# A change to a kernel

A Trainium2 kernel in raw Bass. Each change is traced through the code before it is run; then its result is given, and at the end why.

## The inputs

From the reference program:

~~~python
D_MODEL = 1024
BATCH = 1
SEQ = 512
DEPTH = 2
N_BRANCHES = 4
BRANCH_WIDTH = D_MODEL // 4
HEAD_DIM = 64
N_HEADS = BRANCH_WIDTH // HEAD_DIM
HGRN_CHUNK = 64
IDX_HEADS = 8
IDX_DIM = 32
TOPK_MAX = 256
Q_BLOCK = 128
ROPE_THETA = 10000.0
RWKV_W_LORA = 32
RWKV_A_LORA = 32
RWKV_V_LORA = 32
RWKV_G_LORA = 64
RWKV_COLS = 3 * BRANCH_WIDTH + RWKV_W_LORA + RWKV_A_LORA + RWKV_G_LORA
D_FF = 4 * D_MODEL
NORM_EPS = 1e-6
RWKV_GN_EPS = 64e-5
MASK_VALUE = -1e30
COL_SIZES = (
    BRANCH_WIDTH, BRANCH_WIDTH, BRANCH_WIDTH, BRANCH_WIDTH,
    BRANCH_WIDTH, BRANCH_WIDTH, BRANCH_WIDTH,
    IDX_HEADS * IDX_DIM, IDX_DIM, IDX_HEADS,
    RWKV_COLS,
    BRANCH_WIDTH, BRANCH_WIDTH, BRANCH_WIDTH, N_HEADS,
    N_BRANCHES * D_MODEL,
)
IN_COLS = sum(COL_SIZES)
kernel_name = 'hybrid_gated_hgrn2_dsa_rwkv7_fox'
F32 = jnp.float32
_drawn_inputs = setup_inputs
def setup_inputs(seed: int = 0) -> dict:
    key = jax.random.key(seed)
    ks = jax.random.split(key, 32)
    W = BRANCH_WIDTH
    def nrm(k, shape, scale):
        return scale * jax.random.normal(k, shape, F32)
    def gain(k, n):
        return 1.0 + nrm(k, (DEPTH, n), 0.02)
    return {
        'x': nrm(ks[0], (BATCH, SEQ, D_MODEL), 1.0),
        'norm_mix_pre': gain(ks[1], D_MODEL),
        'norm_mix_post': gain(ks[2], D_MODEL),
        'norm_mlp_pre': gain(ks[3], D_MODEL),
        'norm_mlp_post': gain(ks[4], D_MODEL),
        'w_in': nrm(ks[5], (DEPTH, D_MODEL, IN_COLS), D_MODEL ** -0.5),
        'w_branch': nrm(ks[6], (DEPTH, N_BRANCHES, W, D_MODEL), W ** -0.5),
        'w_out': nrm(ks[7], (DEPTH, D_MODEL, D_MODEL), D_MODEL ** -0.5),
        'hgrn_lb_logits': nrm(ks[8], (DEPTH, W), 1.0),
        'hgrn_norm_w': gain(ks[9], HEAD_DIM),
        'fox_f_bias': 2.0 + nrm(ks[10], (DEPTH, N_HEADS), 0.5),
        'rwkv_mu': jax.random.uniform(ks[11], (DEPTH, RWKV_COLS), F32),
        'rwkv_w0': -3.0 + nrm(ks[12], (DEPTH, W), 1.0),
        'rwkv_w2': nrm(ks[13], (DEPTH, RWKV_W_LORA, W), 0.5 * RWKV_W_LORA ** -0.5),
        'rwkv_a0': nrm(ks[14], (DEPTH, W), 0.5),
        'rwkv_a2': nrm(ks[15], (DEPTH, RWKV_A_LORA, W), RWKV_A_LORA ** -0.5),
        'rwkv_g2': nrm(ks[16], (DEPTH, RWKV_G_LORA, W), RWKV_G_LORA ** -0.5),
        'rwkv_k_k': 0.85 + nrm(ks[17], (DEPTH, W), 0.05),
        'rwkv_k_a': 1.0 + nrm(ks[18], (DEPTH, W), 0.05),
        'rwkv_r_k': nrm(ks[19], (DEPTH, N_HEADS, HEAD_DIM), 0.1),
        'rwkv_ln_w': gain(ks[20], W),
        'rwkv_ln_b': nrm(ks[21], (DEPTH, W), 0.02),
        'rwkv_v0': nrm(ks[22], (DEPTH - 1, W), 0.5),
        'rwkv_v1': nrm(ks[23], (DEPTH - 1, W, RWKV_V_LORA), W ** -0.5),
        'rwkv_v2': nrm(ks[24], (DEPTH - 1, RWKV_V_LORA, W), RWKV_V_LORA ** -0.5),
        'w_up': nrm(ks[25], (DEPTH, D_MODEL, D_FF), D_MODEL ** -0.5),
        'w_down': nrm(ks[26], (DEPTH, D_FF, D_MODEL), D_FF ** -0.5),
    }
def setup_inputs(seed=0):
    import zlib
    import numpy as np
    out = dict(_drawn_inputs(seed))
    spreads = {}
    factors = {'norm_mlp_pre': 2.72,
     'norm_mlp_post': 2.907,
     'hgrn_norm_w': 13.517,
     'rwkv_ln_w': 19.107,
     'rwkv_ln_b': 18.539,
     'norm_mix_post': 2.749,
     'fox_f_bias': 5.521,
     'rwkv_r_k': 4.058}
    for name, (base, spread) in spreads.items():
        noise = np.random.default_rng([zlib.crc32(name.encode()), seed]).standard_normal(out[name].shape)
        drawn = base * np.exp(spread * noise) if base else spread * noise
        out[name] = jnp.asarray(drawn.astype(out[name].dtype))
    for name, factor in factors.items():
        out[name] = (out[name] * factor).astype(out[name].dtype)
    return out
~~~

## The kernel

This version passes the check below. Parts that the changes do not touch are left out, as marked.

~~~python
import numpy as np
import concourse.bass as bass
from concourse import mybir
from contextlib import ExitStack
LAYERS, T, D = 2, 512, 1024
P = 128
KT = D // P
W = D // 4
HD = 64
H = W // HD
NT = T // P
FT = W // P
IH, IDIM, TOPK = 8, 32, min(256, T // 4)
QUARTERS = 4
# ... lines 15 to 40 left out
DENSE = [(name, i) + UNIT[name] for name, i0, i1 in ORDER for i in range(i0, i1)]
MLP0 = len(DENSE)
BANK0 = -MLP0 % 4
INDEX = {(n, i): k for k, (n, i, _, _) in enumerate(DENSE)}
TAKEN_BY = {e: [sum(x[3] == e for x in DENSE[:k + 1]) for k in range(MLP0)] for e in ("act", "dve")}
ACT0, DVE0 = TAKEN_BY["act"][-1], TAKEN_BY["dve"][-1]
UNITS = MLP0 + 16 * QUARTERS
# ... lines 48 to 68 left out
SLOT = [slot_of(c) for c in range(CHUNKS)]
# ... lines 70 to 83 left out
def schedule():
    reach, taken, gated = {}, {}, {}
    at = 0
    def place(key, steps, limit):
        nonlocal at
        at = max(at, min(at + steps, END[INDEX[limit]]))
        reach[key], taken[key], gated[key] = at, at - TAKE_LAG, at - GATE_LAG
# ... lines 91 to 93 left out
        at = max(at, end)
# ... lines 95 to 97 left out
    for lv in range(8):
# ... lines 99 to 114 left out
    for i in range(16):
        for n in range(2):
            place(("b_att", i, n), FILL["b_att"][n][i % 2], ("gate1", 3))
            taken[("b_att", i, n)] = held
    all_of("C", ("gate1", 3))
# ... lines 120 to 133 stand in the diff
    for i in range(4):
        place(("d_prep", i), FILL["d_prep"][i], ("gate3", 3))
    taken[("d_prep", 3)] = at
    held = at
    for i in range(16):
        for n in range(2):
            place(("d_att", i, n), FILL["d_att"][n], ("gate3", 3))
            taken[("d_att", i, n)] = held
    all_of("branches", ("branch3", KT - 1))
    all_of("rest", ("out", KT - 1))
# ... lines 144 to 150 stand in the diff
for name, n in (("pre", 8), ("post", 8), ("mpre", 8), ("mpost", 8), ("hgw", 1), ("lb0", 2), ("lb1", 2),
                ("foxb", 1), ("mu", 7), ("w0", 2), ("a0", 2), ("kk", 2), ("ka", 2), ("rk", 2), ("lnw", 2),
# ... lines 153 to 156 left out
PAR = NPAR + 256 + 64 + 256
# ... lines 158 to 164 left out
LEVELS = [2 ** i for i in range(7)]
def constants():
# ... lines 167 to 172 left out
    def rot(dim):
        half, r = dim // 2, j % dim
# ... lines 175 to 204 left out
    def at(self, layer, k):
        return self.handle, layer * self.per_layer + k
    def up(self, times=1):
        self.count += times
        return self.handle, 1
def trunk_kernel(nc, x_in, wproj, wmerge, wrest, par_in, con_in, mask_in, rope_in, out):
# ... lines 211 to 213 left out
    MUL, ADD, SUB = ALU.mult, ALU.add, ALU.subtract
    ctx = ExitStack()
    with ctx:
        def sb(name, shape, dt=f32):
            return ctx.enter_context(nc.sbuf_tensor(name, shape, dt))
# ... lines 219 to 226 left out
        def signal(name, per_layer):
            signals.append(Signal(ctx.enter_context(nc.semaphore(name)), name, per_layer))
            return signals[-1]
        x = sb("x", [P, KT, T])
        hn = [sb(f"hn_{n}", [P, KT, T], f32r) for n in ("hi", "lo")]
        y0 = nc.sbuf_base
# ... lines 233 to 244 left out
        slab = sb("slab", [P, 20, FT * T])
        assert nc.sbuf_base == slab0 + 20 * FT * T * 4
        wx = [nc.alloc_sbuf_tensor_at(f"wx_{n}", [P, 2, CH], dt, offset=slab0 + i * FT * T * 4)
              for n, dt, i in (("hi", f32r, 4), ("lo", f32r, 6), ("raw", f32, 6))]
# ... lines 249 to 254 stand in the diff
        xsq = mix
        u = [nc.alloc_sbuf_tensor_at(f"u_{n}", [P, KT, T], f32r, offset=slab0 + (8 + 4 * i) * FT * T * 4)
             for i, n in enumerate(("hi", "lo"))]
# ... lines 258 to 260 left out
        msk = sb("msk", [P, 2 * len(LEVELS) * P], u8)
        par = sb("par", [P, PAR])
        tmp = sb("tmp", [P, 4, T])
        rstd = sb("rstd", [P, T])
        small = sb("small", [P, T])
        iw = sb("iw", [P, NT, IH])
        st = sb("st", [P, FT, HD])
        lb = sb("lb", [P, 2, FT])
        col = sb("col", [P, 8, 8])
# ... lines 270 to 272 left out
        ps = [ctx.enter_context(nc.psum_tensor(f"bank{i}", [P, 512], f32)) for i in range(8)]
        def S(i, half=None):
            v = slab[:, i, :].rearrange("p (t n) -> p t n", t=FT)
            return v if half is None else v[:, half, :]
        def C(name, lo=0, hi=P, n=P):
            return con[lo:hi, CC[name]:CC[name] + n]
        def pcol(name, i=0, lo=0, hi=P):
            return par[lo:hi, PC[name] + i:PC[name] + i + 1]
# ... lines 281 to 303 stand in the diff
        v2w = par[0:32, NPAR + 320:NPAR + 576]
        once = ctx.enter_context(nc.semaphore("tables_loaded"))
# ... lines 306 to 314 left out
        carrier = ctx.enter_context(nc.semaphore("wait_carrier"))
# ... lines 316 to 320 left out
        dense_done = signal("dense_done", UNITS)
        w_hi_done = signal("weights_hi_ready", CHUNKS)
        w_split = signal("weights_split", CHUNKS)
        act_took = signal("act_took_dense", ACT0)
        dve_took = signal("dve_took_dense", DVE0 + 16 * QUARTERS)
        relu_done = signal("relu_ready", 8 * QUARTERS)
        hid_hi = signal("hidden_hi_ready", 8 * QUARTERS)
        dve_step = signal("dve_step", 192)
        act_step = signal("act_step", 9)
        in_sq = signal("entry_squared", 2 * KT)
        entry_added = signal("entry_squares_added", 1)
        o_sq = signal("out_squared", KT + 4)
        d_sq = signal("down_squared", KT + 4)
# ... lines 334 to 413 left out
        c_til = signal("c_operands_ready", 1)
        c_tr = signal("c_transposed", 6)
# ... lines 416 to 427 stand in the diff
        c_uu = signal("c_solution_taken", NT)
        c_y = signal("c_outputs_ready", NT)
        c_yu = signal("c_outputs_taken", NT)
        c_s = signal("c_state_update_ready", NT)
        c_st = signal("c_state_ready", NT + 1)
        c_sum = signal("c_state_summed", NT)
# ... lines 434 to 519 left out
        def _(pe):
# ... lines 521 to 523 left out
            for L in layers():
# ... lines 525 to 547 left out
                def dense(place_):
                    for s_ in range(step[0], REACH[place_]):
                        d = sum(e <= s_ for e in END)
                        name, i, kind, _ = DENSE[d]
                        k = s_ - (END[d - 1] if d else 0)
                        c = CHUNK_OF[d]
                        src = u if name in RAW or name == "out" else hn
                        if k == 0:
                            begin(d)
                        if name == "bs":
                            pe.wait_ge(*h_norm.at(L, k + 1))
                        o_ = bank(d)
                        if kind == "tm":
                            tt = 2 * i + k // 4
                            pair = SLOT[c - i]
                            for k_ in (2 * (k % 4), 2 * (k % 4) + 1):
                                ins = product3(o_[:, (tt % 2) * W:(tt % 2 + 1) * W].rearrange("p (a n) -> p a n", a=2),
                                               [h[:, k_, tt * P:(tt + 1) * P] for h in src],
                                               [w[:, pair:pair + 2, k_ * P:(k_ + 1) * P] for w in wsp], k_ == 0, k_ == KT - 1)
                        elif kind == "br":
                            ins = product3(o_[:, :], weights(c, i % 4 * FT + k), [v[:, int(name[-1]) % 2, k, :] for v in y],
                                           k == 0, k == FT - 1)
                        else:
                            ins = product3(o_[:, :], weights(c, k), [v[:, k, :] for v in src], k == 0, k == KT - 1)
                        if s_ + 1 == END[d]:
                            ins.then_inc(*dense_done.up())
                    step[0] = REACH[place_]
# ... lines 575 to 668 left out
                def lora_out(i_, b):
                    lo = i_ // FT * 32
# ... lines 671 to 683 left out
                k_ = S(1)
                for lv in range(8):
                    dense(("a_level", lv))
                    pe.wait_ge(*a_ops.at(L, lv + 1))
                    for pair in (0, 2):
                        if lv:
                            pe.wait_ge(*a_sc_used.at(L, (lv - 1) * NT + pair + 2))
                        for i in range(4):
                            c, t = pair + i // 2, i % 2
                            cs = slice(c * P, (c + 1) * P)
                            for b in (pair, pair + 1):
                                lo = (b % 2) * HD
# ... lines 696 to 719 left out
                for c in range(NT):
# ... lines 721 to 724 left out
                    for t in range(FT):
                        for h in (2 * t, 2 * t + 1):
                            lo = (h % 2) * HD
# ... lines 728 to 733 left out
                    for h in range(H):
                        lo, t = (h % 2) * HD, h // 2
# ... lines 736 to 763 left out
                for b in range(1, NT):
                    for t in range(2):
                        if n_ix:
                            pe.wait_ge(*b_relu.at(L, n_ix))
                        for j in range(4):
                            lo = j * IDIM
# ... lines 770 to 795 left out
                for t in range(FT):
                    pe.wait_ge(*c_sq.at(L, t + 1))
                    mm(ps[4 + t][:, :], C("blk"), S(5, t), start=True, stop=True).then_inc(*c_ss.up())
                dense(("c_prep", 0))
                for t in range(FT):
# ... lines 801 to 803 left out
                    mm(ps[6 + t][:, :], C("blk"), S(0, t), start=True, stop=True).then_inc(*c_ss.up())
# ... lines 805 to 807 left out
                for src in (8, 5, 14):
                    for half in range(2):
                        if n_tr >= 4:
                            pe.wait_ge(*(c_trv if n_tr % 2 else c_tru).at(L, 1))
                        for cc in range(2):
                            for t in range(FT):
                                ins = pe.transpose(ps[4 + (n_tr + 2) % 4][:, cc * 256 + t * P:cc * 256 + (t + 1) * P],
                                                   S(src)[:, t, (2 * half + cc) * P:(2 * half + cc + 1) * P], C("ident"))
                        ins.then_inc(*c_tr.up())
                        n_tr += 1
                pe.wait_ge(*c_tru.at(L, 2))
# ... lines 819 to 928 stand in the diff
                dense(("c_norm", 0))
                for t in range(FT):
                    pe.wait_ge(*c_csq.at(L, t + 1))
                    if t == 0:
                        pe.wait_ge(*c_st.at(L, NT + 1))
                    mm(ps[6 + t][:, :], C("blk"), S(5, t), start=True, stop=True).then_inc(*c_var.up())
# ... lines 935 to 950 left out
                pe.wait_ge(*act_took.at(L, TAKEN_BY["act"][INDEX[("dv", 1)]]))
# ... lines 952 to 958 left out
                for k in range(KT):
# ... lines 960 to 964 left out
                    for m in range(2):
                        ins = out_rows_of(m, k)
                        if k == KT - 1:
                            ins.then_inc(*dense_done.up())
                for m in (2, 3):
# ... lines 970 to 972 left out
                    ins.then_inc(*dense_done.up())
# ... lines 974 to 1021 left out
                last = QUARTERS - 1
# ... lines 1023 to 1041 left out
        def _(act):
            fn = act.activation
            def link(ins, sig=act_step):
                ins.then_inc(*sig.up())
                act.wait_ge(*sig.at(L, sig.count))
# ... lines 1047 to 1075 left out
            for L in layers():
# ... lines 1077 to 1111 left out
                def take(place_):
                    take_steps(TAKEN_TO[place_], REACH[place_] - TAKE_LAG)
# ... lines 1114 to 1292 left out
                if L:
                    act.wait_ge(*c_vh.at(0, 1))
                    fn(S(11, 0)[0:32, :], ps[5][0:32, :], ACT.Copy).then_inc(*c_vhc.up())
# ... lines 1296 to 1316 left out
                fn(col[:, 3, :], col[:, 4, :], ACT.Exp, scale=-fade).then_inc(*c_exd.up())
                if L == 0:
                    fn(v1st[:, :, :].rearrange("p t n -> p (t n)"), slab[:, 14, :], ACT.Copy)
                take("c_start")
                take(("c_prep", 0))
                tmf = [slab[:, i, :] for i in (1, 2, 4)]
                for n_tr in (0, 2, 4):
# ... lines 1324 to 1347 stand in the diff
                    fn(rhs_[:, :, 1, :], ps[4][:, 0:P].rearrange("p (t v) -> p t v", v=HD), ACT.Copy).then_inc(*c_bu.up())
                    take(("c_out", c, 0))
                    act.wait_ge(*c_u.at(L, c + 1))
                    fn(R_[:, 256:512], ps[5][:, 0:256], ACT.Copy).then_inc(*c_uu.up())
                    take(("c_out", c, 1))
# ... lines 1353 to 1359 stand in the diff
                    fn(S(5, t), S(3, t), ACT.Square).then_inc(*c_csq.up())
                take(("c_norm", 1))
# ... lines 1362 to 1370 left out
                fn(s5, s5, ACT.Ln, bias=C("ones", SM_F, SM_F + H, 1)).then_inc(*d_ln.up())
                take(("d_prep", 0))
                for h in range(H):
                    act.wait_ge(*d_bc.at(L, h + 1))
                    fn(S(14 + h // 2, h % 2), ps[4 + h][:, :], ACT.Copy).then_inc(*d_bcu.up())
# ... lines 1376 to 1380 left out
                def out_taken(m, n=None):
                    cols = slice(0, T) if n is None else HALF[n]
                    act.wait_ge(*(out_half.at(L, m - 3) if n == 0 else dense_done.at(L, outs + m + 1)))
                    if n == 0 and m > 4:
                        act.wait_ge(*added.at(L, m - 4))
                    b_ = ps[(4 + m) % 8][:, cols]
                    if n == 0:
                        fn(mix[:, m, cols], b_, ACT.Copy)
                    fn(tmp[:, m % 4, cols] if m else rstd[:, :], b_, ACT.Square).then_inc(*o_sq.up())
                    if n != 0:
                        fn(mix[:, m, cols], b_, ACT.Copy).then_inc(*act_took.up())
# ... lines 1392 to 1395 left out
                for m in range(4, KT):
                    act.wait_ge(*merged.at(L, 2 * KT + m + 1))
                    fn(u[0][:, m, :], acc[:, m, :], ACT.Copy).then_inc(*m_hi.up())
# ... lines 1399 to 1457 left out
                last = QUARTERS - 1
# ... lines 1459 to 1489 left out
        def _(pool):
            pool.memset(v1st[:, :, :], 0.0).then_inc(cleared, 1)
            for L in layers():
                def lo_pieces(s_):
                    for n in range(4):
                        cs = slice(n * W, (n + 1) * W)
# ... lines 1496 to 1540 left out
        def _(dve):
            tt, ts, stt = dve.tensor_tensor, dve.tensor_scalar, dve.scalar_tensor_tensor
            def link(ins, sig=dve_step):
                ins.then_inc(*sig.up())
                dve.wait_ge(*sig.at(L, sig.count))
# ... lines 1546 to 1565 left out
            dve.tensor_copy(ident_r, C("ident"))
# ... lines 1567 to 1572 left out
            for L in layers():
                def carry_wait():
                    dve.sem_inc(carrier, 1)
# ... lines 1576 to 1609 left out
                def gated(place_):
                    gated_to(GATED_TO[place_])
# ... lines 1612 to 1832 left out
                def top_k(masked, probs):
                    top = {1: col[:, 0, :], 2: col[:, 3, :], 3: col[:, 4, :]}
# ... lines 1835 to 1864 left out
                for t in range(FT):
                    carry_wait()
# ... lines 1867 to 1902 left out
                for t in range(FT):
                    tt(S(0, t), ps[6 + t][:, :], S(14, t), MUL)
# ... lines 1905 to 1964 stand in the diff
                link(ins, c_cen)
                dve.wait_ge(*c_var.at(L, 2))
# ... lines 1967 to 1980 left out
                dve.wait_ge(*dense_done.at(L, INDEX[("branch0", KT - 1)] + 1))
# ... lines 1982 to 1989 left out
                carry_wait()
# ... lines 1991 to 2007 left out
                def gather(total, n, k, sig):
                    return tt(total[:, HALF[n]], total[:, HALF[n]], tmp[:, k, HALF[n]], ADD).then_inc(*sig.up())
# ... lines 2010 to 2080 left out
def pack_weights(inputs):
# ... lines 2082 to 2086 left out
    for l in range(LAYERS):
# ... lines 2088 to 2096 left out
        for n in range(4):
            for i in range(KT):
                cs = slice(P * i, P * (i + 1))
# ... lines 2100 to 2105 left out
def pack_params(inputs):
    par = np.zeros((LAYERS, P, PAR), np.float32)
# ... lines 2108 to 2135 left out
    con, msk, rope = constants()
# ... lines 2137 to 2146 left out
~~~

## The check

Each version is built for the chip and then run in the instruction-level simulator with its race detector on. The run must end, and the outputs must be finite and agree with the reference within bounds. A version can fail by a data race, a semaphore race, a deadlock, NaN or inf, wrong values, a read of memory that it has not written, or a refusal by the build. The simulator fills memory that was never written with NaN and refuses most reads of bytes that still belong to an earlier tile.

## Change 1, to the kernel above

~~~diff
--- before.py
+++ after.py
@@ -120,14 +120,15 @@
     place("c_start", FILL["c_start"], ("gate2", 2))
     for i in range(2):
         place(("c_prep", i), FILL["c_prep"][i], ("gate2", 2))
-    for c in range(NT):
+    for g in range(NT // 2):
         for n in range(2):
-            place(("c_mask", c, n), FILL["c_mask"][n], ("gate2", 2))
+            place(("c_mask", g, n), FILL["c_mask"][n], ("gate2", 2))
         for lv in range(1, 7):
             for n in range(2):
-                place(("c_level", c, lv, n), FILL["c_level"][n], ("gate2", 2))
-        for i in range(3):
-            place(("c_out", c, i), FILL["c_out"][i], ("gate2", 2))
+                place(("c_level", g, lv, n), FILL["c_level"][n], ("gate2", 2))
+        for c in (2 * g, 2 * g + 1):
+            for i in range(4 - c % 2):
+                place(("c_out", c, i), FILL["c_out"][c % 2][i], ("gate2", 2))
     for i in range(2):
         place(("c_norm", i), FILL["c_norm"], ("dv", 1))
     all_of("D", ("gate2", 3))
@@ -144,7 +145,7 @@
     return reach, taken, gated
 TAKE_LAG, GATE_LAG = 4, 2
 FILL = {"a_level": (8, 8, 8, 8, 8, 8, 8, 8), "a_keys": 2, "a_chunk": 2, "a_norm": 4, "b_rope": (8, 4, 4, 3, 3, 3, 3), "b_ix": 1, "b_topk": (5, 6),
-        "b_att": ((1, 1), (1, 0)), "c_start": 4, "c_prep": (16, 13), "c_mask": (1, 3), "c_level": (1, 1), "c_out": (1, 1, 0), "c_norm": 4,
+        "b_att": ((1, 1), (1, 0)), "c_start": 4, "c_prep": (16, 13), "c_mask": (2, 3), "c_level": (2, 2), "c_out": ((1, 1, 2, 2), (1, 1, 0)), "c_norm": 4,
         "d_prep": (20, 10, 5, 5), "d_att": (1, 1)}
 REACH, TAKEN_TO, GATED_TO = schedule()
 PC, _n = {}, 0
@@ -249,6 +250,7 @@
         wy = [nc.alloc_sbuf_tensor_at(f"wy_{n}", [P, 2, CH], dt, offset=y0 + i * 2 * FT * T * 4)
               for n, dt, i in (("hi", f32r, 0), ("lo", f32r, 1), ("raw", f32, 1))]
         extra = (wx, wy)
+        y_f = nc.alloc_sbuf_tensor_at("y_f32", [P, 4, FT * T], f32, offset=y0)
         acc = slab[:, 16:20, :].rearrange("p a (t n) -> p (a t) n", n=T)
         mix = slab[:, 0:4, :].rearrange("p a (t n) -> p (a t) n", n=T)
         cum = [nc.alloc_sbuf_tensor_at(f"cum_{n}", [P, T], f32r, offset=slab0 + (4 * FT + i) * T * 4) for i, n in enumerate(("hi", "lo"))]
@@ -281,23 +283,27 @@
         def gain_col(name, m):
             return npre[:, m:m + 1] if name == "npre" else pcol(name, m)
         def heads(ap):
-            return ap.rearrange("p (h t) -> p h t", h=H)
+            return ap.rearrange("p (h t) -> p h t", t=P)
         def over_heads(ap):
             return ap[:, None, :].to_broadcast([P, H, P])
+        def over_pair(ap):
+            return ap[:, None, :].to_broadcast([P, 2 * H, P])
         def halves(ap, n, half):
             return ap.rearrange("p (b two n) -> p b two n", two=2, n=n)[:, :, half, :]
         def packed(ap, n):
             return ap.rearrange("p (b n) -> p b n", n=n)
-        def level_half(side, k, n, half):
+        def level_half(side, k, n, half, nh=H):
             m = (side * len(LEVELS) + k) * P
             v = halves(msk[:, m:m + P], n, half)
-            return v[:, None, :, :].to_broadcast([P, H, P // (2 * n), n])
+            return v[:, None, :, :].to_broadcast([P, nh, P // (2 * n), n])
         def level(side, k):
             m = (side * len(LEVELS) + k) * P
             return over_heads(msk[:, m:m + P])
         def half(i):
             return slab[:, i // 2, (i % 2) * T:(i % 2 + 1) * T]
-        c_halves = [half(i) for i in (24, 25, 26, 27, 28, 29, 31, 18, 19)]
+        c_lt = [half(24), rstd[:, :]]
+        c_halves = [half(25), half(26), half(27), slab[:, 14, :], y_f[:, 0, :], half(31)]
+        c_pps = [slab[:, 9, :], y_f[:, 2, :]]
         c_pairs = [slab[:, 12, :], slab[:, 13, :]]
         lora = par[:, NPAR:NPAR + 256]
         v1w = par[:, NPAR + 256:NPAR + 320].rearrange("p (t n) -> p t n", t=FT)
@@ -416,12 +422,12 @@
         c_tru = signal("c_transposes_taken_even", 3)
         c_trv = signal("c_transposes_taken_odd", 3)
         c_m = signal("c_pairwise_ready", 6 * NT)
-        c_mu = signal("c_pairwise_masked", 6 * NT)
-        c_x1 = signal("c_inverse_started", NT)
-        c_pp = signal("c_level_product_ready", 6 * NT)
-        c_ppu = signal("c_level_product_masked", 6 * NT)
-        c_xx = signal("c_level_inverse_ready", 11 * NT)
-        c_xxu = signal("c_level_inverse_taken", 11 * NT)
+        c_mu = signal("c_pairwise_masked", 7 * NT)
+        c_x1 = signal("c_inverse_started", NT // 2)
+        c_pp = signal("c_level_product_ready", 6 * NT // 2)
+        c_ppu = signal("c_level_product_masked", 6 * NT // 2)
+        c_xx = signal("c_level_inverse_ready", 11 * NT // 2)
+        c_xxu = signal("c_level_inverse_taken", 11 * NT // 2)
         c_b = signal("c_rhs_ready", NT)
         c_bu = signal("c_rhs_taken", NT)
         c_u = signal("c_solution_ready", NT)
@@ -819,110 +825,133 @@
                 pe.wait_ge(*c_trv.at(L, 2))
                 RT, AA, KK, BB = S(6), S(7), S(8), S(5)
                 tm = [slab[:, i, :].rearrange("p (c n) -> p c n", c=NT) for i in (1, 2, 4)]
-                LTm, MTm, RBm, RKm, X_, XT_, R_, *PPs = c_halves
-                for c in range(NT):
+                MTm, RBm, RKm, X_, XT_, R_ = c_halves
+                def pairwise(c, a_, b_, banks, col0, last=True):
                     cs = slice(c * P, (c + 1) * P)
-                    for i, ops in ((0, ((BB, AA), (KK, AA))), (2, ((BB, RT), (KK, RT))), (4, ((AA, BB),))):
-                        if i == 2:
-                            dense(("c_mask", c, 0))
-                            if c:
-                                pe.wait_ge(*c_yu.at(L, c))
-                                pe.wait_ge(*c_sum.at(L, c))
-                            else:
-                                pe.wait_ge(*c_tru.at(L, 3))
-                                pe.wait_ge(*c_trv.at(L, 3))
-                        if i == 4:
-                            pe.wait_ge(*c_mu.at(L, 6 * c + 2))
-                        for m, (a_, b_) in enumerate(ops):
-                            for t in range(FT):
-                                for side in range(2):
-                                    lo = side * HD
-                                    ins = mm(ps[4 + (i + side) % 4][:, (m * 2 + t) * P:(m * 2 + t + 1) * P],
-                                             a_[lo:lo + HD, t, cs], b_[lo:lo + HD, t, cs], start=True, stop=True)
-                                    if m == len(ops) - 1 and t == FT - 1:
-                                        ins.then_inc(*c_m.up())
-                    dense(("c_mask", c, 1))
-                    pe.wait_ge(*c_mu.at(L, 6 * c + 6))
-                    pe.wait_ge(*c_x1.at(L, c + 1))
+                    for t in range(FT):
+                        for side in range(2):
+                            lo = side * HD
+                            ins = mm(banks[side][:, col0 + t * P:col0 + (t + 1) * P],
+                                     a_[lo:lo + HD, t, cs], b_[lo:lo + HD, t, cs], start=True, stop=True)
+                            if last and t == FT - 1:
+                                ins.then_inc(*c_m.up())
+                for g in range(NT // 2):
+                    c0, c1 = 2 * g, 2 * g + 1
+                    pairwise(c0, BB, AA, (ps[4], ps[5]), 0, False)
+                    pairwise(c0, KK, AA, (ps[4], ps[5]), 256)
+                    dense(("c_mask", g, 0))
+                    if g:
+                        pe.wait_ge(*c_yu.at(L, c0))
+                        pe.wait_ge(*c_sum.at(L, c0))
+                    else:
+                        pe.wait_ge(*c_tru.at(L, 3))
+                        pe.wait_ge(*c_trv.at(L, 3))
+                    pairwise(c0, BB, RT, (ps[6], ps[7]), 0, False)
+                    pairwise(c0, KK, RT, (ps[6], ps[7]), 256)
+                    pe.wait_ge(*c_mu.at(L, 14 * g + 2))
+                    pairwise(c1, BB, AA, (ps[4], ps[5]), 0)
+                    pe.wait_ge(*c_mu.at(L, 14 * g + 4))
+                    pairwise(c0, AA, BB, (ps[6], ps[7]), 0, False)
+                    pairwise(c1, AA, BB, (ps[6], ps[7]), 256)
+                    dense(("c_mask", g, 1))
+                    pe.wait_ge(*c_mu.at(L, 14 * g + 8))
+                    pe.wait_ge(*c_x1.at(L, g + 1))
                     for lv in range(1, 6):
                         if lv > 1:
-                            pe.wait_ge(*c_xxu.at(L, 11 * c + 2 * (lv - 1)))
+                            pe.wait_ge(*c_xxu.at(L, 11 * g + 2 * (lv - 1)))
                         n = LEVELS[lv]
                         def level_product(bank_, stat, mov, side, blocks_=range(2)):
-                            for h in range(H):
+                            for h in range(2 * H):
                                 for r in blocks_:
                                     rs = slice(r * HD, (r + 1) * HD)
                                     cs_ = slice(h * P + r * HD, h * P + (r + 1) * HD)
                                     o_ = bank_[rs, h * HD + r * HD // 2:h * HD + (r + 1) * HD // 2]
-                                    ins = mm(packed(o_, n), stat[rs, cs_], halves(mov[rs, cs_], n, side), start=True, stop=True)
+                                    ins = mm(packed(o_, n), stat(h, rs, r), halves(mov[rs, cs_], n, side), start=True, stop=True)
                             return ins
+                        def lower(h, rs, r):
+                            return c_lt[h // H][rs, h % H * P + r * HD:h % H * P + (r + 1) * HD]
+                        def of(mat):
+                            return lambda h, rs, r: mat[rs, h * P + r * HD:h * P + (r + 1) * HD]
                         pe.sem_inc(carrier, 1)
-                        level_product(ps[4], LTm, X_, 0).then_inc(*c_pp.up())
-                        dense(("c_level", c, lv, 0))
-                        pe.wait_ge(*c_ppu.at(L, 6 * c + lv))
-                        PP = PPs[lv % 2]
+                        level_product(ps[4], lower, X_, 0).then_inc(*c_pp.up())
+                        dense(("c_level", g, lv, 0))
+                        pe.wait_ge(*c_ppu.at(L, 6 * g + lv))
+                        PP = c_pps[lv % 2]
                         pe.sem_inc(carrier, 1)
-                        level_product(ps[5], XT_, PP, 0, range(2 if lv < 5 else 1)).then_inc(*c_xx.up())
-                        level_product(ps[6], PP, XT_, 1).then_inc(*c_xx.up())
-                        dense(("c_level", c, lv, 1))
+                        level_product(ps[5], of(XT_), PP, 0, range(2 if lv < 5 else 1)).then_inc(*c_xx.up())
+                        level_product(ps[6], of(PP), XT_, 1).then_inc(*c_xx.up())
+                        dense(("c_level", g, lv, 1))
                     top, low = slice(0, HD), slice(HD, P)
-                    pe.wait_ge(*c_xxu.at(L, 11 * c + 10))
+                    pe.wait_ge(*c_xxu.at(L, 11 * g + 10))
                     pe.sem_inc(carrier, 1)
-                    for h in range(H):
-                        h1, h2, hh = h * P, h * P + HD, slice(h * HD, (h + 1) * HD)
-                        ins = mm(ps[4][low, hh], LTm[top, h2:h2 + HD], X_[top, h1:h1 + HD], start=True, stop=True)
+                    for h in range(2 * H):
+                        h1, hh = h * P, slice(h * HD, (h + 1) * HD)
+                        ins = mm(ps[4][low, hh], c_lt[h // H][top, h % H * P + HD:h % H * P + P], X_[top, h1:h1 + HD], start=True, stop=True)
                     ins.then_inc(*c_pp.up())
-                    dense(("c_level", c, 6, 0))
-                    pe.wait_ge(*c_ppu.at(L, 6 * c + 6))
+                    dense(("c_level", g, 6, 0))
+                    pe.wait_ge(*c_ppu.at(L, 6 * g + 6))
                     pe.sem_inc(carrier, 1)
-                    for h in range(H):
+                    for h in range(2 * H):
                         h2, hh = h * P + HD, slice(h * HD, (h + 1) * HD)
-                        ins = mm(ps[6][top, hh], PPs[0][low, hh], XT_[low, h2:h2 + HD], start=True, stop=True)
+                        ins = mm(ps[6][top, hh], c_pps[0][low, hh], XT_[low, h2:h2 + HD], start=True, stop=True)
                     ins.then_inc(*c_xx.up())
-                    dense(("c_level", c, 6, 1))
-                    pe.wait_ge(*c_st.at(L, c + 1))
-                    for t in range(FT):
-                        for side in range(2):
-                            lo = side * HD
-                            mm(ps[7 if side == 0 else 4][:, t * HD:(t + 1) * HD], AA[lo:lo + HD, t, cs], st[lo:lo + HD, t, :],
-                               start=True, stop=False)
-                        for side in range(2):
-                            h = 2 * t + side
-                            ins = mm(ps[7 if side == 0 else 4][:, t * HD:(t + 1) * HD], MTm[:, h * P:(h + 1) * P],
-                                     tm[2][:, c, h * HD:(h + 1) * HD], start=False, stop=True)
-                    ins.then_inc(*c_b.up())
-                    dense(("c_out", c, 0))
-                    pe.wait_ge(*c_bu.at(L, c + 1))
-                    pe.wait_ge(*c_xxu.at(L, 11 * c + 11))
-                    for h in range(H):
-                        hs = slice(h * HD, (h + 1) * HD)
-                        ins = mm(ps[5][:, hs], XT_[:, h * P:(h + 1) * P], R_[:, hs], start=True, stop=True)
-                    ins.then_inc(*c_u.up())
-                    dense(("c_out", c, 1))
-                    pe.wait_ge(*c_uu.at(L, c + 1))
-                    pe.sem_inc(carrier, 1)
-                    U_ = R_[:, 256:512]
-                    def pair(t):
-                        for side in range(2):
-                            h = 2 * t + side
-                            yield slice(side * HD, side * HD + HD), slice(h * HD, (h + 1) * HD), slice(h * P, (h + 1) * P)
-                    for t in range(FT):
-                        ts_ = slice(t * P, (t + 1) * P)
-                        for ls, hs, hp in pair(t):
-                            mm(ps[6][ls, ts_], st[ls, t, :], RT[ls, t, cs], start=True, stop=False)
-                        for ls, hs, hp in pair(t):
-                            mm(ps[6][ls, ts_], U_[:, hs], RBm[:, hp], start=False, stop=False)
-                        for ls, hs, hp in pair(t):
-                            ins = mm(ps[6][ls, ts_], tm[2][:, c, hs], RKm[:, hp], start=False, stop=True)
-                    ins.then_inc(*c_y.up())
-                    for t in range(FT):
-                        ts_ = slice(t * HD, (t + 1) * HD)
-                        for ls, hs, hp in pair(t):
-                            mm(ps[7][ls, ts_], tm[1][:, c, hs], U_[:, hs], start=True, stop=False)
-                        for ls, hs, hp in pair(t):
-                            ins = mm(ps[7][ls, ts_], tm[0][:, c, hs], tm[2][:, c, hs], start=False, stop=True)
-                    ins.then_inc(*c_s.up())
-                    dense(("c_out", c, 2))
+                    dense(("c_level", g, 6, 1))
+                    for c in (2 * g, 2 * g + 1):
+                        cs = slice(c * P, (c + 1) * P)
+                        pe.wait_ge(*c_st.at(L, c + 1))
+                        if c % 2:
+                            pe.wait_ge(*c_mu.at(L, 14 * g + 14))
+                        for t in range(FT):
+                            for side in range(2):
+                                lo = side * HD
+                                mm(ps[7 if side == 0 else 4][:, t * HD:(t + 1) * HD], AA[lo:lo + HD, t, cs], st[lo:lo + HD, t, :],
+                                   start=True, stop=False)
+                            for side in range(2):
+                                h = 2 * t + side
+                                ins = mm(ps[7 if side == 0 else 4][:, t * HD:(t + 1) * HD], MTm[:, h * P:(h + 1) * P],
+                                         tm[2][:, c, h * HD:(h + 1) * HD], start=False, stop=True)
+                        ins.then_inc(*c_b.up())
+                        dense(("c_out", c, 0))
+                        pe.wait_ge(*c_bu.at(L, c + 1))
+                        pe.wait_ge(*c_xxu.at(L, 11 * g + 11))
+                        for h in range(H):
+                            hs = slice(h * HD, (h + 1) * HD)
+                            ins = mm(ps[5][:, hs], XT_[:, (c % 2 * H + h) * P:(c % 2 * H + h + 1) * P], R_[:, hs], start=True, stop=True)
+                        ins.then_inc(*c_u.up())
+                        dense(("c_out", c, 1))
+                        pe.wait_ge(*c_uu.at(L, c + 1))
+                        pe.sem_inc(carrier, 1)
+                        U_ = R_[:, 256:512]
+                        def pair(t):
+                            for side in range(2):
+                                h = 2 * t + side
+                                yield slice(side * HD, side * HD + HD), slice(h * HD, (h + 1) * HD), slice(h * P, (h + 1) * P)
+                        for t in range(FT):
+                            ts_ = slice(t * P, (t + 1) * P)
+                            for ls, hs, hp in pair(t):
+                                mm(ps[6][ls, ts_], st[ls, t, :], RT[ls, t, cs], start=True, stop=False)
+                            for ls, hs, hp in pair(t):
+                                mm(ps[6][ls, ts_], U_[:, hs], RBm[:, hp], start=False, stop=False)
+                            for ls, hs, hp in pair(t):
+                                ins = mm(ps[6][ls, ts_], tm[2][:, c, hs], RKm[:, hp], start=False, stop=True)
+                        ins.then_inc(*c_y.up())
+                        for t in range(FT):
+                            ts_ = slice(t * HD, (t + 1) * HD)
+                            for ls, hs, hp in pair(t):
+                                mm(ps[7][ls, ts_], tm[1][:, c, hs], U_[:, hs], start=True, stop=False)
+                            for ls, hs, hp in pair(t):
+                                ins = mm(ps[7][ls, ts_], tm[0][:, c, hs], tm[2][:, c, hs], start=False, stop=True)
+                        ins.then_inc(*c_s.up())
+                        if c % 2 == 0:
+                            pairwise(c + 1, KK, AA, (ps[4], ps[5]), 0, False)
+                            pairwise(c + 1, BB, RT, (ps[4], ps[5]), 256)
+                            dense(("c_out", c, 2))
+                            pe.wait_ge(*c_yu.at(L, c + 1))
+                            pe.wait_ge(*c_sum.at(L, c + 1))
+                            pairwise(c + 1, KK, RT, (ps[6], ps[7]), 0)
+                            dense(("c_out", c, 3))
+                        else:
+                            dense(("c_out", c, 2))
                 pe.wait_ge(*c_yu.at(L, NT))
                 for t in range(FT):
                     mm(ps[4 + t][:, :], C("blk"), S(3, t), start=True, stop=True).then_inc(*c_mean.up())
@@ -1324,24 +1353,26 @@
                     act.wait_ge(*c_tr.at(L, n_tr + 1))
                     fn(tmf[n_tr // 2][:, 0:T], ps[4 + (n_tr + 2) % 4][:, :], ACT.Copy).then_inc(*c_tru.up())
                 take(("c_prep", 1))
-                X_, XT_, R_ = c_halves[4:7]
+                X_, XT_, R_ = c_halves[3:6]
                 for c in range(NT):
-                    take(("c_mask", c, 1))
-                    for k_ in range(11):
-                        act.wait_ge(*c_xx.at(L, 11 * c + k_ + 1))
+                    g = c // 2
+                    if c % 2 == 0:
+                        take(("c_mask", g, 1))
+                    for k_ in range(11) if c % 2 == 0 else ():
+                        act.wait_ge(*c_xx.at(L, 11 * g + k_ + 1))
                         n = LEVELS[k_ // 2 + 1]
                         tgt, bk, side = (X_, 5, 0) if k_ % 2 == 0 and k_ < 10 else (XT_, 6, 1)
                         if k_ == 10:
-                            ins = fn(heads(XT_)[0:HD, :, HD:P], ps[6][0:HD, 0:256].rearrange("p (h n) -> p h n", h=H), ACT.Copy)
+                            ins = fn(heads(XT_)[0:HD, :, HD:P], ps[6][0:HD, :].rearrange("p (h n) -> p h n", h=2 * H), ACT.Copy)
                         else:
                             for r in range(1 if k_ == 8 else 2):
                                 rs = slice(r * HD, (r + 1) * HD)
-                                into = tgt[rs, :].rearrange("p (h r b two n) -> p h r b two n", r=2, two=2, h=H, n=n)[:, :, r, :, side, :]
-                                from_ = ps[bk][rs, 0:256].rearrange("p (h r b n) -> p h r b n", r=2, h=H, n=n)[:, :, r, :, :]
+                                into = tgt[rs, :].rearrange("p (h r b two n) -> p h r b two n", r=2, two=2, h=2 * H, n=n)[:, :, r, :, side, :]
+                                from_ = ps[bk][rs, :].rearrange("p (h r b n) -> p h r b n", r=2, h=2 * H, n=n)[:, :, r, :, :]
                                 ins = fn(into, from_, ACT.Copy)
                         ins.then_inc(*c_xxu.up())
                         if k_ % 2 or k_ == 10:
-                            take(("c_level", c, k_ // 2 + 1, 1))
+                            take(("c_level", g, k_ // 2 + 1, 1))
                     act.wait_ge(*c_b.at(L, c + 1))
                     rhs_ = R_[:, 0:256].rearrange("p (t two v) -> p t two v", two=2, v=HD)
                     fn(rhs_[:, :, 0, :], ps[7][:, 0:P].rearrange("p (t v) -> p t v", v=HD), ACT.Copy)
@@ -1353,7 +1384,7 @@
                     act.wait_ge(*c_y.at(L, c + 1))
                     fn(S(3)[:, :, c * P:(c + 1) * P], ps[6][:, 0:256].rearrange("p (t n) -> p t n", t=FT), ACT.Copy)\
                         .then_inc(*c_yu.up())
-                    take(("c_out", c, 2))
+                    take(("c_out", c, 3 - c % 2))
                 take(("c_norm", 0))
                 act.wait_ge(*c_cen.at(L, 1))
                 for t in range(FT):
@@ -1905,60 +1936,82 @@
                 link(tt(slab[:, 8, :], slab[:, 8, :], slab[:, 13, :], MUL), c_til)
                 link(dve.memset(st[:, :, :], 0.0), c_st)
                 gated(("c_prep", 1))
-                LTm, MTm, RBm, RKm, X_, XT_, R_, *PPs = c_halves
+                X_, XT_ = c_halves[3:5]
                 for n_tr in (1, 3, 5):
                     dve.wait_ge(*c_tr.at(L, n_tr + 1))
                     dve.tensor_copy(slab[:, (1, 2, 4)[n_tr // 2], T:2 * T], ps[4 + (n_tr + 2) % 4][:, :]).then_inc(*c_trv.up())
-                dve.tensor_copy(heads(X_), over_heads(C("ident")))
-                dve.tensor_copy(heads(XT_), over_heads(C("ident")))
-                link(dve.tensor_copy(heads(PPs[1]), over_heads(C("ident"))))
-                for c in range(NT):
-                    def by_parity(ap, par):
-                        return ap.rearrange("p (t two n) -> p t two n", two=2, n=P)[:, :, par, :]
-                    gated(("c_mask", c, 0))
-                    for i in range(6):
-                        dve.wait_ge(*c_m.at(L, 6 * c + i + 1))
-                        if i < 4:
-                            pair = c_pairs[i // 2].rearrange("p (m t two n) -> p m t two n", m=2, two=2, n=P)
-                            mask = C("slt" if i < 2 else "sle")[:, None, None, :].to_broadcast([P, 2, FT, P])
-                            ins = tt(pair[:, :, :, i % 2, :], ps[4 + i][:, :].rearrange("p (m t n) -> p m t n", m=2, n=P),
-                                     mask, MUL)
-                        else:
-                            carry_wait()
-                            m0 = len(LEVELS) * P
-                            ins = dve.copy_predicated(by_parity(X_, i % 2), msk[:, m0:m0 + P][:, None, :].to_broadcast([P, FT, P]),
-                                                      ps[i][:, 0:256].rearrange("p (t n) -> p t n", n=P))
-                        ins.then_inc(*c_mu.up())
-                        if i == 3:
-                            dve.wait_ge(*c_mu.at(L, 6 * c + 2))
-                            carry_wait()
-                            dve.copy_predicated(heads(XT_), level(0, 0), heads(LTm)).then_inc(*c_x1.up())
+                dve.wait_ge(*dense_done.at(L, INDEX[("branch0", KT - 1)] + 1))
+                dve.tensor_copy(heads(X_), over_pair(C("ident")))
+                dve.tensor_copy(heads(XT_), over_pair(C("ident")))
+                link(dve.tensor_copy(heads(c_pps[1]), over_pair(C("ident"))))
+                def by_parity(ap, par):
+                    return ap.rearrange("p (t two n) -> p t two n", two=2, n=P)[:, :, par, :]
+                def mask_pairs(pairs, side, bank_, name):
+                    pair = pairs.rearrange("p (m t two n) -> p m t two n", m=2, two=2, n=P)
+                    mask = C(name)[:, None, None, :].to_broadcast([P, 2, FT, P])
+                    tt(pair[:, :, :, side, :], bank_[:, :].rearrange("p (m t n) -> p m t n", m=2, n=P), mask, MUL).then_inc(*c_mu.up())
+                def mask_one(into, side, bank_, col0, name):
+                    mask = C(name)[:, None, :].to_broadcast([P, FT, P])
+                    tt(by_parity(into, side), bank_[:, col0:col0 + 256].rearrange("p (t n) -> p t n", n=P), mask, MUL).then_inc(*c_mu.up())
+                for g in range(NT // 2):
+                    gated(("c_mask", g, 0))
+                    for side in range(2):
+                        dve.wait_ge(*c_m.at(L, 12 * g + side + 1))
+                        mask_pairs(c_pairs[0], side, ps[4 + side], "slt")
+                    for side in range(2):
+                        dve.wait_ge(*c_m.at(L, 12 * g + side + 3))
+                        mask_pairs(c_pairs[1], side, ps[6 + side], "sle")
+                    for side in range(2):
+                        dve.wait_ge(*c_m.at(L, 12 * g + side + 5))
+                        mask_one(c_lt[1], side, ps[4 + side], 0, "slt")
+                    for side in range(2):
+                        dve.wait_ge(*c_m.at(L, 12 * g + side + 7))
+                        carry_wait()
+                        m0 = len(LEVELS) * P
+                        dve.copy_predicated(by_parity(X_, side), msk[:, m0:m0 + P][:, None, :].to_broadcast([P, 2 * FT, P]),
+                                            ps[6 + side][:, :].rearrange("p (t n) -> p t n", n=P)).then_inc(*c_mu.up())
+                    dve.wait_ge(*c_mu.at(L, 14 * g + 6))
+                    for k_ in range(2):
+                        carry_wait()
+                        ins = dve.copy_predicated(heads(XT_[:, k_ * T:(k_ + 1) * T]), level(0, 0), heads(c_lt[k_]))
+                    ins.then_inc(*c_x1.up())
                     for lv in range(1, 7):
-                        dve.wait_ge(*c_pp.at(L, 6 * c + lv))
+                        dve.wait_ge(*c_pp.at(L, 6 * g + lv))
                         if lv == 6:
-                            dve.tensor_copy(PPs[0][HD:P, 0:256], ps[4][HD:P, 0:256]).then_inc(*c_ppu.up())
+                            dve.tensor_copy(c_pps[0][HD:P, 0:512], ps[4][HD:P, :]).then_inc(*c_ppu.up())
                         else:
                             carry_wait()
                             n = LEVELS[lv]
-                            dve.copy_predicated(halves(PPs[lv % 2], n, 0).rearrange("p (h b) n -> p h b n", h=H),
-                                                level_half(1, lv, n, 0), packed(ps[4][:, 0:256], n)
-                                                .rearrange("p (h b) n -> p h b n", h=H)).then_inc(*c_ppu.up())
+                            dve.copy_predicated(halves(c_pps[lv % 2], n, 0).rearrange("p (h b) n -> p h b n", h=2 * H),
+                                                level_half(1, lv, n, 0, 2 * H), packed(ps[4][:, :], n)
+                                                .rearrange("p (h b) n -> p h b n", h=2 * H)).then_inc(*c_ppu.up())
                         if lv != 5:
-                            link(dve.tensor_copy(heads(PPs[(lv + 1) % 2]), over_heads(C("ident"))))
-                        gated(("c_level", c, lv, 1))
-                    gated(("c_out", c, 1))
-                    if c + 1 < NT:
-                        dve.tensor_copy(heads(X_), over_heads(C("ident")))
-                        dve.wait_ge(*c_u.at(L, c + 1))
-                        dve.tensor_copy(heads(XT_), over_heads(C("ident")))
-                    dve.wait_ge(*c_s.at(L, c + 1))
-                    for t in range(FT):
-                        ins = tt(st[:, t, :], st[:, t, :], ps[7][:, t * HD:(t + 1) * HD], ADD)
-                    link(ins, c_sum)
-                    for t in range(FT):
-                        ins = ts(st[:, t, :], st[:, t, :], col[:, 3, t * NT + c:t * NT + c + 1], None, MUL)
-                    link(ins, c_st)
-                    gated(("c_out", c, 2))
+                            link(dve.tensor_copy(heads(c_pps[(lv + 1) % 2]), over_pair(C("ident"))))
+                        gated(("c_level", g, lv, 1))
+                    for c in (2 * g, 2 * g + 1):
+                        gated(("c_out", c, 1))
+                        if c == 1:
+                            dve.tensor_copy(heads(X_), over_pair(C("ident")))
+                            dve.wait_ge(*c_u.at(L, c + 1))
+                            dve.tensor_copy(heads(XT_), over_pair(C("ident")))
+                        dve.wait_ge(*c_s.at(L, c + 1))
+                        for t in range(FT):
+                            ins = tt(st[:, t, :], st[:, t, :], ps[7][:, t * HD:(t + 1) * HD], ADD)
+                        link(ins, c_sum)
+                        for t in range(FT):
+                            ins = ts(st[:, t, :], st[:, t, :], col[:, 3, t * NT + c:t * NT + c + 1], None, MUL)
+                        link(ins, c_st)
+                        gated(("c_out", c, 2))
+                        if c % 2 == 0:
+                            for side in range(2):
+                                dve.wait_ge(*c_m.at(L, 12 * g + side + 9))
+                                mask_one(c_halves[0], side, ps[4 + side], 0, "slt")
+                            for side in range(2):
+                                mask_one(c_halves[1], side, ps[4 + side], 256, "sle")
+                            for side in range(2):
+                                dve.wait_ge(*c_m.at(L, 12 * g + side + 11))
+                                mask_one(c_halves[2], side, ps[6 + side], 0, "sle")
+                            gated(("c_out", c, 3))
                 dve.wait_ge(*c_mean.at(L, 2))
                 for t in range(FT):
                     ins = stt(S(3, t), ps[4 + t][:, :], -1.0 / HD, S(3, t), MUL, ADD)
~~~

### Trace

1. The diff, hunk by hunk.
 - `schedule()`: places keyed by pair `g` for `c_mask` and `c_level`; `c_out` by chunk, four places on even chunks and three on odd.
 - `FILL`: `c_mask` (2,3), `c_level` (2,2), `c_out` two tuples of lengths 4 and 3.
 - `y_f`: a new f32 view at `y0`, [P,4,1024], 16384 bytes.
 - Helpers: `heads` splits by `t=P`; `over_pair`; `level_half` takes `nh`. `c_lt` = half(24) and `rstd`; X_ = slab 14, XT_ = y_f[0], R_ = half(31); `c_pps` = slab 9 and y_f[2].
 - Signals: `c_mu` 7*NT; `c_x1`, `c_pp`, `c_ppu`, `c_xx`, `c_xxu` halved.
 - PE loop: two chunks' inverse together, banks 4 to 7.
 - ACT loop: 11 takes per pair, 512 columns wide.
 - DVE loop: masks by pair, odd chunk's remaining masks after the even chunk, and an earlier wait on `branch0`.

2. Signal totals. `c_m` per pair: KK·AA c0 2, KK·RT c0 2, BB·AA c1 2, AA·BB c1 2, then after the even chunk BB·RT 2 and KK·RT 2, so 12; two pairs give 24 = 6*NT. `c_mu`: 2+2+2+2 and then 2+2+2 = 14, two pairs 28 = 7*NT. `c_x1` 2, `c_pp` 12, `c_xx` 22. All equal their declarations.

3. Keys. `range(4 - c % 2)` gives places 0..3 for even c and 0..2 for odd. ACT takes `("c_out", c, 3 - c % 2)`: 3 or 2. DVE calls `gated(("c_out", c, 3))` only for even c. `c_mask` and `c_level` are read with g everywhere. No key is missing.

4. Shapes. X_ holds 8 heads of 128 = 1024. Bank 4 holds 8*64 = 512 columns, exactly 2 KiB. In `level_product`, h=7, r=1 writes columns 480:512. At n=2, `packed(ps[4][:, :], n)` has 256 blocks as 8 by 32, and `halves(c_pps)` also has 256. For `copy_predicated` into X_, bank 6 has four blocks: c0 t=0,1 and c1 t=0,1; `by_parity(X_, side)` picks heads side, 2+side, 4+side, 6+side. The odd chunk therefore gets heads 4..7, matching `(c % 2 * H + h)`. At `k_ == 10` both sides are [64, 8, 64].

5. Names. `c_pairs[0]` is slab 12: m=0 fills half(24) = `c_lt[0]`, m=1 fills half(25) = MTm. Slab 13 gives RBm and RKm. `MTm, RBm, RKm, X_, XT_, R_ = c_halves` has six entries; `c_halves[3:6]` and `[3:5]` agree.

6. Banks 4 and 5, first pair. DVE mask_pairs raise `c_mu` to 2 after reading them; PE waits `14 * g + 2` before BB·AA of c1. Banks 6 and 7: PE waits `14 * g + 4` before AA·BB, then `14 * g + 8` before the levels. Does PE overwrite bank 4's c1 product before DVE reads it? That read is `c_mu` 5, below 8. Closed.

7. Banks after the even chunk. Bank 4 was last read by ACT before `c_bu`, bank 5 before `c_uu`; PE waited for both before the second pairwise set. Banks 6 and 7 get KK·RT only after `c_yu` c+1 and `c_sum` c+1. For the odd chunk, `c_mu` 14g+14 precedes writes to 7, 4, 5 and 6. DVE reads bank 4 at `c_m` 12g+9, raised by side 0's last write; the following side 1 write goes to bank 5. For g=1, the first pairwise follows c=1's `c_bu` and `c_uu`, and banks 6/7 wait for `c_yu` 2 and `c_sum` 2. No bank conflict.

8. MTm, RBm, RKm for the odd chunk. DVE overwrites them after `c_m` 12g+9, which PE raises after c_b and c_y of the even chunk. The Trainium skill states that matmuls start and complete in program order, so those reads are finished. At g=1 the pair masks follow `c_m` 13, again behind c=1's matmuls.

9. X_ and XT_ reset at `c == 1`. X_'s last reader is the level-6 product, before `c_pp` 6, which DVE waited for; ACT's last X_ write precedes `c_xxu` 10, on which that product waited. XT_ is reset after `c_u` 2, following c=1's read and, through PE, ACT's `c_xxu` 11. The last pair needs no reset. `c_pps[1]` is reset at lv 6, after its lv 5 readers.

10. First use of XT_ and c_pps[1] on y. y_f[0] and y_f[2] are the index-0 halves of y hi and lo, used by branches 0 and 2; branch 1 uses index 1, untouched. DVE waits `dense_done` of `("branch0", KT - 1)` before the identity copies, so the PE reads are over. Branch 2's y comes after `c_var`, later in PE order than every use of XT_. Bytes are all written by the identity copies first.

11. Can that new wait deadlock? PE proceeds through `dense(("c_mask", 0, 0))` and then needs `c_mu` 2, so branch0 must end by that reach. C begins after `all_of("C", ("gate1", 3))` with 4+16+13+2 = 35 more steps. `ORDER` is left out, so its place is not shown; y's alternation by branch parity fits branch0 being read before C's own block. No printed line shows a cycle.

12. `rstd` as `c_lt[1]`. Its printed other uses are the out-projection squares, far later; entry-norm lines are left out. Group 1's overwrite at `c_m` 17 follows group 0's level products. X_ over slab 14 follows `c_tr` 6, and the `v1st` copy precedes ACT's first `c_tru`, on which PE's fifth transpose waits. Slab 9 was already used for both PPs.

13. `dve_step` stays 192 although the default links in this block fall from 1+20 to 1+10. Since `at` adds `layer * per_layer`, must the count be exact? The `layers()` body is left out. Whether it tops up the count is not printed; this remains open, and nothing shown makes it a fault.

14. Progress of the other waits. DVE's `gated(("c_out", c, 2))` needs dense issued before PE's `c_yu`/`c_sum` waits, and `c_sum` was raised before that gate. PE's `c_mu` 14 is reached after DVE has `c_m` 12g+12, issued before `dense(("c_out", c, 3))`. ACT's final even take comes after `c_yu`. No loop appears.

15. Weighing: arithmetic, counts, banks and buffer lifetimes all close. The riskiest new access is XT_ on the y bytes, closed by the wait on `("branch0", KT - 1)`. Remaining doubt lies in the hidden order of dense units and the unchanged 192. The forecast is a pass.

Verdict before the run: it passes the check (chance of passing: 73 in 100).

### Result

The version deadlocked.

~~~text
DeadlockException: Deadlock detected!
simulate(): machine quiescent with 64 timeline(s) still parked — deadlock:
  core 0 I-13260: parked on SemWait { wait: SyncWait { sync_type: semaphore, id: 142, ant_name: Some("sum_of_squares"), wait_mode: sem_ge_imm, wait_value: Some(7), wait_reg: None }, receive_overhead_ns: 8 }
  core 0 I-15199: parked on SemWait { wait: SyncWait { sync_type: semaphore, id: 127, ant_name: Some("weights_hi_ready"), wait_mode: sem_ge_imm, wait_value: Some(149), wait_reg: None }, receive_overhead_ns: 35 }
[cut]
~~~

## Trying a fix

The cut message shows waits for `sum_of_squares` 7 and `weights_hi_ready` 149, likely early in layer 1, and does not show `dve_step`. Step 13 left the deciding point open. The default `link` waits for `layer * per_layer + count`. The C block made 1 + 4 × 5 default links; run by pair, it makes 1 + 2 × 5, because `for lv in range(1, 7)` now sits under `for g in range(NT // 2)`. If 192 was exact, as it likely was, layer 0 ends at 182. DVE's first link in layer 1 then waits for 193 while its own increment gives 183. DVE parks, and the norm and weight waits likely starve behind it. A repair must make the layer base equal the increments made. Correcting the declaration does that without dummy increments.

~~~diff
--- before.py
+++ after.py
@@ -332,5 +332,5 @@
         relu_done = signal("relu_ready", 8 * QUARTERS)
         hid_hi = signal("hidden_hi_ready", 8 * QUARTERS)
-        dve_step = signal("dve_step", 192)
+        dve_step = signal("dve_step", 182)
         act_step = signal("act_step", 9)
         in_sq = signal("entry_squared", 2 * KT)
~~~

With 182 declared, the first default link of layer 1 waits for 183, which its own increment supplies. The other totals counted in step 2, `c_m` 24, `c_mu` 28, `c_x1` 2, `c_pp` 12 and `c_xx` 22, already match. The risk is that 192 was not the old exact count, or that layer 1 hides a race on the y bytes or `rstd` which the deadlock kept from showing. The matching arithmetic outweighs both. Chance of passing: 88 in 100.

The patched version passed the check.

The run confirms that `dve_step` declared as 182 ends the deadlock; the patched version was not run on a chip. The patch cures the fault and gives up no overlap and no part of the change. That 192 was exact before, and that the two printed waits starve behind the DVE, were guesses at left-out lines, marked "likely". The pass bears out the first and does not show the second separately.

## Why change 1 failed

The rule that decides the case comes from the code: where the next layer's waits on a signal go through `at(L, ...)`, its per-layer constant must equal the increments that the layer before really makes, because `at` places those waits on that constant. Before the change the 21 default links of this block fitted the 192.

A chip would hang too (not run): the Trainium skill's page on debugging hangs lists unsatisfiable semaphore waits as a cause.

The trace in hindsight. Step 13 went wrong. It counted the default links correctly, "from 1+20 to 1+10", then asked whether the hidden `layers()` body "tops up the count" and concluded "nothing shown makes it a fault". That assumed an unseen compensation against three printed lines: `return self.handle, layer * self.per_layer + k`, the DVE `link`, and `signal("dve_step", 192)`. `LAYERS, T, D = 2, 512, 1024` gives a second layer in which the mismatch is met. The patched version alters that one constant and passes.

Step 2 checked totals only for `c_m` and signals whose declarations the diff edits, and left out the one whose count changed while its declaration did not. Step 14's "No loop appears" looked only at waits between engines, and step 15 was false in saying that counts "all close", reducing the mismatch to "Remaining doubt".

To carry over. When a change alters how often a loop increments a semaphore, directly or through a helper such as `link`, recount that semaphore per layer against its declared constant, even if the diff leaves the declaration alone. Where each increment is followed by a wait for it, as in `link`, an overstated constant stops the first such wait of the next layer.
